# A change to a kernel

A Trainium2 kernel in raw Bass. Each change is traced through the code before it is run; then its result is given, and at the end why.

## The inputs

From the reference program:

~~~python
D_MODEL = 1024
BATCH = 1
SEQ = 1024
DEPTH = 1
DEC_BATCH = 8
DEC_SEQ = 16
PAST_LEN = 512
CHUNK = 64
RET_HEADS = 4
RET_DK = 128
RET_DV = 128
ROPE_BASE = 10000.0
ATT_HEADS = 4
ATT_HEAD_DIM = 128
IDX_HEADS = 8
IDX_DIM = 64
TOPK_MAX = 256
Q_BLOCK = 128
NUM_BUCKETS = 32
MAX_DISTANCE = 128
N_GROUPS = 4
EXPERTS_PER_GROUP = 8
N_EXPERTS = N_GROUPS * EXPERTS_PER_GROUP
TOP_E = 2
D_EXPERT = 256
ROW_BLOCK = 128
EPS = 1e-6
NEG_INF = -1e30
RET_WIDTH = RET_HEADS * RET_DV
ATT_WIDTH = ATT_HEADS * ATT_HEAD_DIM
MIX_WIDTH = RET_WIDTH + ATT_WIDTH
PROJ_SIZES = (RET_HEADS * RET_DK, RET_HEADS * RET_DK, RET_WIDTH, RET_WIDTH, ATT_WIDTH, ATT_WIDTH, ATT_WIDTH, IDX_HEADS * IDX_DIM, IDX_DIM, IDX_HEADS)
N_PROJ = 2 * RET_HEADS * RET_DK + 2 * RET_WIDTH + 3 * ATT_WIDTH + IDX_HEADS * IDX_DIM + IDX_DIM + IDX_HEADS
kernel_name = 'hybrid_retention_dsa_hmoe_stream'
_drawn_inputs = setup_inputs
def setup_inputs(seed: int = 0) -> dict:
    key = jax.random.key(seed)
    ks = jax.random.split(key, 20)
    f32 = jnp.float32
    def nrm(k, shape, scale):
        return jax.random.normal(k, shape, f32) * scale
    return {
        'x_prompt': nrm(ks[0], (BATCH, SEQ, D_MODEL), 1.0),
        'x_sample': nrm(ks[1], (DEC_BATCH, DEC_SEQ, D_MODEL), 1.0),
        'cache_attn_k': nrm(ks[2], (DEPTH, DEC_BATCH, PAST_LEN, ATT_HEADS, ATT_HEAD_DIM), 1.0),
        'cache_attn_v': nrm(ks[3], (DEPTH, DEC_BATCH, PAST_LEN, ATT_HEADS, ATT_HEAD_DIM), 1.0),
        'cache_idx_k': nrm(ks[4], (DEPTH, DEC_BATCH, PAST_LEN, IDX_DIM), 1.0),
        'state_ret': nrm(ks[5], (DEPTH, DEC_BATCH, RET_HEADS, RET_DK, RET_DV), 1.0),
        'rel_bias': nrm(ks[6], (NUM_BUCKETS, ATT_HEADS), 0.1),
        'g_mix': 1.0 + nrm(ks[7], (DEPTH, D_MODEL), 0.01),
        'w_in': nrm(ks[8], (DEPTH, D_MODEL, N_PROJ), D_MODEL ** -0.5),
        'g_ret': 1.0 + nrm(ks[9], (DEPTH, RET_WIDTH), 0.01),
        'w_out': nrm(ks[10], (DEPTH, MIX_WIDTH, D_MODEL), MIX_WIDTH ** -0.5),
        'g_ffn': 1.0 + nrm(ks[11], (DEPTH, D_MODEL), 0.01),
        'w_group': nrm(ks[12], (DEPTH, D_MODEL, N_GROUPS), D_MODEL ** -0.5),
        'b_group': nrm(ks[13], (DEPTH, N_GROUPS), 0.01),
        'w_expert_router': nrm(ks[14], (DEPTH, D_MODEL, N_GROUPS, EXPERTS_PER_GROUP), D_MODEL ** -0.5),
        'b_expert_router': nrm(ks[15], (DEPTH, N_GROUPS, EXPERTS_PER_GROUP), 0.01),
        'w_gate': nrm(ks[16], (DEPTH, N_EXPERTS, D_MODEL, D_EXPERT), D_MODEL ** -0.5),
        'w_up': nrm(ks[17], (DEPTH, N_EXPERTS, D_MODEL, D_EXPERT), D_MODEL ** -0.5),
        'w_down': nrm(ks[18], (DEPTH, N_EXPERTS, D_EXPERT, D_MODEL), D_EXPERT ** -0.5),
        'g_final': 1.0 + nrm(ks[19], (D_MODEL,), 0.01),
    }
def setup_inputs(seed=0):
    import zlib
    import numpy as np
    out = dict(_drawn_inputs(seed))
    spreads = {}
    factors = {'rel_bias': 4.443,
     'b_group': 5.485,
     'b_expert_router': 11.05,
     'g_final': 181.986,
     'g_ret': 4.652,
     'g_ffn': 2.695}
    for name, (base, spread) in spreads.items():
        noise = np.random.default_rng([zlib.crc32(name.encode()), seed]).standard_normal(out[name].shape)
        drawn = base * np.exp(spread * noise) if base else spread * noise
        out[name] = __import__('jax').numpy.asarray(drawn.astype(out[name].dtype))
    for name, factor in factors.items():
        out[name] = (out[name] * factor).astype(out[name].dtype)
    return out
~~~

## The kernel

This version passes the check below. Parts that the changes do not touch are left out, as marked.

~~~python
import math
from contextlib import ExitStack
import numpy as np
import concourse.bass as bass
from concourse import mybir
F32 = mybir.dt.float32
I32 = mybir.dt.int32
F32R = mybir.dt.float32r
ALU = mybir.AluOpType
ACT = mybir.ActivationFunctionType
AX = mybir.AxisListType.X
P = 128
D = 1024
# ... lines 14 to 16 left out
T = TP + 1
# ... lines 18 to 22 left out
NG, EPG = 4, 8
NE = NG * EPG
DE = 256
NOVER = 17
NBLK = NE + NOVER
EPS = 1e-6
NEG = -1e30
# ... lines 30 to 32 left out
SCORES = [P * (b + 1) for b in range(FIRST_B, TP)] + [PAST + P]
NSC = len(SCORES)
WORDS = 53200
EXPERT_W = 2 * KD * DE + 2 * D
HEAD_W = 2 * P + 6
BY_DVE, BY_ACT = (0, 1, 2), (3, 4, 5, 6)
# ... lines 39 to 43 left out
def decays():
    return (1.0 - np.exp2(-5.0 - np.arange(RH))).astype(np.float64)
def const_table():
    i = np.arange(P)
    blk = (i[None, :] // NS) == (i[:, None] // NS)
    parts = {
        "ident": np.eye(P),
        "rows_b": (i[:, None] // NS) == np.arange(NB)[None, :],
        "same": blk,
        "other": np.where(blk, 0, NEG),
        "rep16": (i[:, None] < NS) & ((i[None, :] % NS) == i[:, None]),
        "thr_sign": np.tile([SCORES[j] - 2 * topk(j) + 1.5 for j in BY_ACT], (P, 1)),
        "before": i[:, None] < i[None, :],
        "ones": np.ones((P, P)),
# ... lines 58 to 64 stand in the diff
    at, n = {}, 0
    for k, a in parts.items():
        at[k] = (n, n + a.shape[1])
        n += a.shape[1]
    return np.concatenate([a.astype(np.float32) for a in parts.values()], 1), at
def head_tables():
    i = np.arange(P)
# ... lines 72 to 74 left out
    return np.concatenate([np.concatenate([
        np.where(dif >= 0, kd * x ** -(i[:, None] + 1.0), 0),
        np.where((dif >= 0) & blk, kd * x ** -(i[:, None] % NS + 1.0), 0),
        np.stack([kd * x ** (P - 1.0 - i), kd * x ** (NS - 1.0 - i % NS), x ** (i + 1.0), x ** (i % NS + 1.0),
                  np.full(P, x ** P), np.full(P, x ** NS)], 1)], 1) for x in decays()], 1).astype(np.float32)
def rotary_tables():
    half = P // 2
    inv = np.float32(10000.0) ** (-np.arange(half, dtype=np.float32) / np.float32(half))
    pos = np.concatenate([np.arange(SEQ), np.tile(PAST + np.arange(NS), NB)]).astype(np.float32)
    ang = (pos[:, None] * inv[None, :]).astype(np.float32).astype(np.float64)
    cos, sin = np.cos(ang), np.concatenate([-np.sin(ang), np.sin(ang)], 1)
    return [np.ascontiguousarray(a.reshape(T, P, -1).transpose(1, 0, 2)).astype(np.float32) for a in (cos, sin)]
def bucket_onehot():
    rel = np.arange(-255, 128)
    nb = BUCKETS // 2
    exact = nb // 2
    n = np.abs(rel)
    nf = np.maximum(n, 1).astype(np.float32)
    far = exact + (np.log(nf / np.float32(exact)) / np.float32(math.log(MAXDIST / exact)) * np.float32(nb - exact)).astype(np.int32)
    b = np.where(rel > 0, nb, 0) + np.where(n < exact, n, np.minimum(far, nb - 1))
    return np.pad((b[None, :] == np.arange(BUCKETS)[:, None]).astype(np.float32), ((0, 0), (0, 1)))
CONST, CAT = const_table()
LATE = CAT["before"][0]
# ... lines 98 to 100 left out
def build(nc, i_, o_):
    ctx = ExitStack()
    with ctx:
# ... lines 104 to 106 left out
        def bank(n, start=0, width=512):
            return psum[:, 512 * n + start:512 * n + start + width]
        def sem(name):
            return ctx.enter_context(nc.semaphore(name))
        top, places = [0], []
        def place(at, words, pattern=None, dtype=F32, **kw):
            places.append(at)
            a = nc.alloc_sbuf_tensor_at(f"place{len(places)}", [P, words], dtype, offset=arena_at + 4 * at, align_bytes=4)[:, :]
            return a.rearrange(pattern, **kw) if pattern else a
        def take(words, pattern=None, **kw):
            top[0] += words
            return place(top[0] - words, words, pattern, **kw)
        def take_rounded(words, pattern=None, **kw):
            return take(words, pattern, dtype=F32R, **kw)
# ... lines 121 to 124 left out
        def C(name):
            start, end = CAT[name]
            return cst[:, start:end] if start < LATE else cst_late[:, start - LATE:end - LATE]
# ... lines 128 to 145 left out
        mark_hi = top[0]
        top[0] = mark_mix
# ... lines 148 to 154 left out
        top[0] = mark_hi
# ... lines 156 to 160 left out
        top[0] = mark_hi + KD * 648
# ... lines 162 to 176 left out
        top[0] = mark_mix + 4 * NTOK + KD * 512
        qkT = [take(2 * P) for _ in range(2)]
        assert top[0] <= mark
        top[0] = mark_hi
        w_hi, w_lo = (take_rounded(KD * 512, "p (k n) -> p k n", k=KD) for _ in range(2))
# ... lines 182 to 194 left out
        w4_first = place(mark_mix + 4 * NTOK, KD * 384, "p (k n) -> p k n", k=KD)
        top[0] = mark_hi
        w4_hi, w4_lo = (take_rounded(KD * 384, "p (k n) -> p k n", k=KD) for _ in range(2))
        w4_raw = place(mark_hi + KD * 384, KD * 384, "p (k n) -> p k n", k=KD)
# ... lines 199 to 203 left out
        prob = [take(D) for _ in range(2)]
        probT_at = top[0]
        probT = [take(D, "p (s q) -> p s q", s=8) for _ in range(2)]
# ... lines 207 to 209 left out
        tie_count = [place(probT_at + D * n, D) for n in range(2)]
        last_reached = [place(probT_at + sum(SCORES[:j]) // 4, n // 4).bitcast(mybir.dt.uint8) for j, n in enumerate(SCORES)]
        w_out = place(mark_h, 8 * D, "p (c n) -> p c n", c=8)
        w_out_lo = place(mark_h, 8 * D, "p (c n) -> p c n", F32R, c=8)
        g_ffn = place(mark_h + 8 * D, D)
        mixT_lo = place(mark_mix, 8 * NTOK, "p (c n) -> p c n", F32R, c=8)
# ... lines 216 to 223 stand in the diff
        slots = take(2 * T, "p (j t) -> p j t", j=2).bitcast(I32)
        gates = take(2 * T, "p (j t) -> p j t", j=2)
        block_frames = take(NBLK).bitcast(I32)
        over_meta = take(NOVER + 1).bitcast(I32)
        mark_route = top[0]
        h2 = [take(D) for _ in range(2)]
        h2T = [take(D, "p (k n) -> p k n", k=KD) for _ in range(2)]
        mix_hi = [take_rounded(D, "p (c n) -> p c n", c=8) for _ in range(2)]
        w_route = take(KD * 36, "p (k n) -> p k n", k=KD)
        b_route = take(36)
# ... lines 234 to 249 stand in the diff
        w_dn = [place(a + 2 * KD * DE, 2 * D, "p (k n) -> p k n", k=2) for a in w_up_at]
        top[0] = mark_route
        x_rows = [take(D) for _ in range(2)]
        xT = [take(D, "p (k n) -> p k n", k=KD) for _ in range(2)]
        silu6, hid = ([take(DE) for _ in range(2)] for _ in range(2))
        hidT = [take(DE, "p (k n) -> p k n", k=2) for _ in range(2)]
        y_rows = [take(D) for _ in range(2)]
        frames_now = [take(1).bitcast(I32) for _ in range(2)]
        top[0] = mark_h
        y_in = [[take(D) for _ in range(2)] for _ in range(2)]
        out_rows, sq7 = ([take(D) for _ in range(2)] for _ in range(2))
        g_final = take(D)
        ssq7, rstd7 = take(T), take(T)
        assert top[0] <= mark
        back_to(mark)
        consts_in = sem("consts_in")
        x_landed = [sem(f"x_landed{n}") for n in range(3)]
        w_idx_in, small_in = sem("w_idx_in"), sem("small_in")
        ssq_done, ms_done, rstd_done, h_done, tr_done, hT_done = (sem(n) for n in ("ssq_done", "ms_done", "rstd_done", "h_done", "tr_done", "hT_done"))
        proj1_done, proj1_read = sem("proj1_done"), sem("proj1_read")
        pool_set, zeroed = sem("pool_set"), sem("zeroed")
        bias_ps, bias_vec_done, bias_out, bias_in = sem("bias_ps"), sem("bias_vec_done"), sem("bias_out"), sem("bias_in")
        both_same, both_cross, iq_zero_done = sem("both_same"), sem("both_cross"), sem("iq_zero_done")
        idx_out = sem("idx_out")
        idx_done, relu_done, acc_done = sem("idx_done"), sem("relu_done"), sem("acc_done")
        dve = sem("dve")
        low_done, hi_done, lo_done = sem("low_done"), sem("hi_done"), sem("lo_done")
        pair_in = [sem(f"pair_in{n}") for n in range(2)]
        w_raw_in, w_hi_done, w_lo_done = sem("w_raw_in"), sem("w_hi_done"), sem("w_lo_done")
        rot_in, head_in = sem("rot_in"), [sem(f"head_in{n}") for n in range(2)]
        pivot_done, signs_done, search_done, ret_done = (sem(n) for n in (
            "pivot_done", "signs_done", "search_done", "ret_done"))
        (proj_done, proj_rot, proj_copied, rot_done, kdec_done, vzero_done, qzero_done, gate_done, qkT_ps, qkT_done,
         sc_ps, sc_done, o_ps, o_done, u_ps, state_done, var_done, sd_done, on_done, mix_ps, mix_done) = (sem(n) for n in (
            "proj_done", "proj_rot", "proj_copied", "rot_done", "kdec_done", "vzero_done", "qzero_done", "gate_done", "qkT_ps", "qkT_done",
            "sc_ps", "sc_done", "o_ps", "o_done", "u_ps", "state_done", "var_done", "sd_done", "on_done", "mix_ps", "mix_done"))
        s_old_in, s_new_out, state_out, s_new_done = sem("s_old_in"), sem("s_new_out"), sem("state_out"), sem("s_new_done")
        silu_done = sem("silu_done")
# ... lines 288 to 294 left out
        expert_out = nc.dram_tensor("expert_out", (NBLK * P, D), F32).ap()
        h2_dram = nc.dram_tensor("normed_frames", (NTOK, D), F32).ap()
# ... lines 297 to 304 left out
        def key_tiles(b):
            return b + 1 if b < TP else 5
        def groups_before(i):
            return sum(GROUPS[:i])
# ... lines 309 to 314 stand in the diff
        def stand(engine):
            engine.sem_inc(stood, 1)
        def after(engine, semaphore, value):
            if not isinstance(value, int) or value > 0:
# ... lines 319 to 327 left out
        class Order:
            def __init__(self):
                self.base, self.n = 0, 0
            def link(self, v, instruction):
# ... lines 332 to 334 left out
        stood = sem("stood")
        w_att_in, kv_out, v_used = (sem(n) for n in ("w_att_in", "kv_out", "v_used"))
        cache_in = [sem(f"cache_in{n}") for n in range(RING)]
        kth_add, masks_done = sem("kth_add"), sem("masks_done")
        (pj_done, pj_read, kt_ps, kt_done, qz4_done, lg_ps, lm_done, nb_done, ex_done, rs_done, pn_done, tp_ps, tp_read, ov_ps, ov_read,
         kc_ps, kc_done) = (sem(n) for n in ("pj_done", "pj_read", "kt_ps", "kt_done", "qz4_done", "lg_ps", "lm_done", "nb_done",
# ... lines 341 to 346 stand in the diff
        y_out = [sem(f"y_out{n}") for n in range(2)]
        now_done, x6_ps, xT_done, gu_ps, silu6_done, hid_done, hid_ps, hidT_done, dn_ps, y_act, y_dve = (sem(n) for n in (
            "now_done", "x6_ps", "xT_done", "gu_ps", "silu6_done", "hid_done", "hid_ps", "hidT_done", "dn_ps", "y_act", "y_dve"))
        w_over_in, x_over_in, over_out = sem("w_over_in"), sem("x_over_in"), sem("over_out")
        g_final_in, x2_done, ssq7_done, ms7_done, rstd7_done, out_done = (sem(n) for n in (
            "g_final_in", "x2_done", "ssq7_done", "ms7_done", "rstd7_done", "out_done"))
        y7_in = [sem(f"y7_in{n}") for n in range(2)]
        y7_out = [sem(f"y7_out{n}") for n in range(2)]
        w_out_in, route_in = sem("w_out_in"), sem("route_in")
        h2_out = [sem(f"h2_out{n}") for n in range(2)]
        (wo_ps, x1_done, ssq5_done, ms5_done, rstd5_done, h2_done, h2tr_ps, h2T_done, rt_ps, rt_done) = (sem(n) for n in (
            "wo_ps", "x1_done", "ssq5_done", "ms5_done", "rstd5_done", "h2_done", "h2tr_ps", "h2T_done", "rt_ps", "rt_done"))
        block = ctx.enter_context(nc.Block())
        @block.sync
        def _(sp):
# ... lines 362 to 366 left out
            for t in range(8):
# ... lines 368 to 370 left out
                if t == 2:
                    for to, c0, n in ((0, COL["iq"], 512), (512, COL["ik"], ID), (576, COL["ik"], ID + IH)):
                        sp.dma_start(w_idx[:, :, to:to + n], w_in[:, :, c0:c0 + n]).then_inc(w_idx_in, 16)
# ... lines 374 to 386 left out
            def load_attention_weights(h, to):
                for m, n in enumerate(("aq", "ak", "av")):
                    sp.dma_start(to[:, :, m * P:(m + 1) * P], w_in[:, :, COL[n] + h * P:COL[n] + (h + 1) * P]).then_inc(w_att_in, 16)
# ... lines 390 to 393 left out
            sp.dma_start(bias_dram, bias_vec[0:AH, :].unsqueeze(1).broadcast_to([AH, P, 3 * P])).then_inc(bias_out, 16)
# ... lines 395 to 407 left out
            sp.dma_start(expert_out[NE * P:, :].rearrange("(n p) d -> p n d", p=P),
                         v_zero.rearrange("p b c -> p (b c)").unsqueeze(1).broadcast_to([P, NOVER, D])).then_inc(fill_out, 16)
# ... lines 410 to 462 left out
            sp.dma_start(w_route[:, :, 0:NG], i_["w_group"][0].rearrange("(p k) n -> p k n", k=KD)).then_inc(route_in, 16)
            sp.dma_start(w_route[:, :, NG:], i_["w_expert_router"][0].rearrange("(p k) g e -> p k (g e)", k=KD)).then_inc(route_in, 16)
            sp.dma_start(cst_late, i_["const"][:, LATE:]).then_inc(route_in, 16)
            sp.dma_start(b_route[:, 0:NG], i_["b_group"][0:1, :].partition_broadcast(P).rearrange("p a n -> p (a n)")).then_inc(route_in, 16)
            sp.dma_start(b_route[:, NG:], i_["b_expert_router"][0:1].rearrange("a g e -> a (g e)").partition_broadcast(P).rearrange("p a n -> p (a n)")).then_inc(route_in, 16)
# ... lines 468 to 472 left out
                sp.dma_start(h2_dram[t * P:(t + 1) * P, :], h2[t % 2]).then_inc(h2_out[t % 2], 16)
            def load_expert(e, m, landed):
                sp.dma_start(w_gu[m][:, 0], i_["w_gate"][0, e].rearrange("(p k) n -> p k n", k=KD)).then_inc(landed, 16)
                sp.dma_start(w_gu[m][:, 1], i_["w_up"][0, e].rearrange("(p k) n -> p k n", k=KD)).then_inc(landed, 16)
                sp.dma_start(w_dn[m], i_["w_down"][0, e].rearrange("(p k) n -> p k n", k=2)).then_inc(landed, 16)
            sp.wait_ge(wo_ps, T)
            sp.wait_ge(h2_done, T)
            for e in range(4):
                load_expert(e, e, w6_in[e])
            def store(e, m):
                sp.wait_ge(y_act, e + 1)
                sp.wait_ge(y_dve, e + 1)
                stand(sp)
                sp.dma_start(expert_out[bass.ts(e, P), :], y_rows[m % 2]).then_inc(y_out[m % 2], 16)
            with sp.Fori(1, NE // 4) as q:
                for m in range(4):
# ... lines 489 to 492 left out
                    sp.dma_start(w_gu[m][:, 0], w_g.rearrange("a (p k) n -> p (a k) n", k=KD)).then_inc(w6_in[m], 16)
                    sp.dma_start(w_gu[m][:, 1], w_u.rearrange("a (p k) n -> p (a k) n", k=KD)).then_inc(w6_in[m], 16)
                    sp.dma_start(w_dn[m], w_d.rearrange("a (p k) n -> p (a k) n", k=2)).then_inc(w6_in[m], 16)
# ... lines 496 to 498 left out
            n_over = sp.value_load(over_meta[0:1, NOVER:NOVER + 1], min_val=0, max_val=NOVER)
            with sp.Fori(0, NOVER) as i:
                with sp.If(i < n_over):
# ... lines 502 to 511 left out
                    sp.dma_start(expert_out[bass.ts(i + NE, P), :], y_rows[0]).then_inc(over_out, 16)
# ... lines 513 to 522 left out
        def _(pool):
# ... lines 524 to 526 left out
            def move_lows(n):
                tiles = query_tiles(n)
                for c in range(4):
# ... lines 530 to 532 left out
                    pool.dma_start(iq_pair[64:128, tiles[0]:tiles[-1] + 1, 2 * c, :], low[0:64]).then_inc(pair_in[c % 2], 16)
                    pool.dma_start(iq_pair[0:64, tiles[0]:tiles[-1] + 1, 2 * c + 1, :], low[64:128]).then_inc(pair_in[c % 2], 16)
# ... lines 535 to 541 left out
            for k in range(KD):
                pool.tensor_tensor(hT_lo[:, k, :], hT[:, k, :], hT_hi[:, k, :], ALU.subtract).then_inc(lo_done, 1)
# ... lines 544 to 550 left out
            with pool.Fori(0, RH // 2) as pair:
                for x in range(2 * T + 1):
                    n, t, m, b = 2 * T * pair + x, x % T, x // T, x % 2
                    if x < 2 * T:
# ... lines 555 to 557 left out
                        pool.tensor_tensor(qk_rot[b], qk_c[b], qk_s[b], ALU.add).then_inc(rot_done, 1)
# ... lines 559 to 567 left out
                        if t == TP:
# ... lines 569 to 573 left out
                            pool.tensor_tensor(v_zero, v_rows[b].unsqueeze(1).broadcast_to([P, NB, P]),
                                               C("rows_b").unsqueeze(2).broadcast_to([P, NB, P]), ALU.mult).then_inc(vzero_done, 1)
# ... lines 576 to 579 left out
            pool.tensor_tensor(pivot, kth_bits, neg_i, ALU.add).then_inc(kth_add, 1)
            pool.wait_ge(search_done, 3)
            pool.tensor_tensor(stays, kth_bits, stays, ALU.add).then_inc(kth_add, 1)
# ... lines 583 to 609 left out
            def fetch(t):
                if t >= 2:
                    pool.wait_ge(x2_done, 2 * (t - 1))
                for j in range(2):
                    pool.indirect_dma_start(y_in[j][t % 2], None, expert_out, bass.IndirectOffsetOnAxis(ap=slots[:, j, t:t + 1], axis=0)).then_inc(y7_in[t % 2], 16)
# ... lines 615 to 621 left out
        def _(act):
# ... lines 623 to 627 left out
            def projected(n):
                tiles = query_tiles(n)
                for c in range(5):
                    g = 5 * n + c
                    act.wait_ge(proj1_done, g + 1)
                    if c < 4:
                        if n == 2:
                            nc.scalar.copy(iqT_s[:, c, :], bank(4 + g % 4, 2 * P, P))
                        got = bank(4 + g % 4, 0, P * len(tiles)).rearrange("p (j c) -> p j c", j=len(tiles))
# ... lines 637 to 729 left out
            def attention(h, w_from, last_head=False):
# ... lines 731 to 735 left out
                for g in range(12):
                    act.wait_ge(pj_done, 12 * h + g + 1)
                    to = aqT[:, 384 * g:384 * g + 384] if g < 3 else akv[:, g - 3, :]
                    nc.scalar.copy(to, bank(g % 4, 0, 384 if g < 3 else 2 * P)).then_inc(pj_read, 1)
# ... lines 740 to 748 left out
                for i in range(T + 1):
                    if i < 4:
                        cached_columns(2 * i)
                    if i < T:
                        act.wait_ge(nb_done, T * h + i + 1)
                        w = P * key_tiles(ORDER[i])
                        nc.scalar.activation(prob[i % 2][:, 0:w], prob[i % 2][:, 0:w], ACT.Exp,
# ... lines 756 to 779 left out
            for t in range(T + 1):
# ... lines 781 to 786 left out
                if t + 2 < T:
                    high_mix(t + 2)
                if t >= 1:
                    act.wait_ge(h2tr_ps, t)
# ... lines 791 to 800 stand in the diff
                nc.scalar.copy(xT[m % 2], bank(2, 0, D).rearrange("p (k n) -> p k n", k=KD)).then_inc(xT_done, 1)
            def gate_silu(e, m):
                act.wait_ge(gu_ps, e + 1)
                after(act, hid_done, e - 1)
# ... lines 805 to 824 left out
            n_over = act.value_load(over_meta[0:1, NOVER:NOVER + 1], min_val=0, max_val=NOVER)
            with act.Fori(0, NOVER) as i:
# ... lines 827 to 836 left out
        def _(v):
            order = Order()
            v.wait_ge(consts_in, 32)
            def norm(t):
                v.wait_ge(ssq_done, t + 1)
                nc.vector.tensor_scalar(ssq[:, t:t + 1], ssq[:, t:t + 1], 1.0 / D, EPS, ALU.mult, ALU.add).then_inc(ms_done, 1)
# ... lines 843 to 846 left out
            def columns(t):
                v.wait_ge(tr_done, t + 1)
                for m in range(2):
                    nc.vector.tensor_tensor(hT[:, 4 * m:4 * m + 4, t * P:(t + 1) * P],
                                            bank(2 * (t % 2) + m).rearrange("p (k n) -> p k n", k=4),
                                            g_mix[:, 4 * m:4 * m + 4].unsqueeze(2).broadcast_to([P, 4, P]), ALU.mult).then_inc(hT_done, 1)
            def lows(n):
                tiles = query_tiles(n)
                for c in range(5):
                    g = 5 * n + c
                    v.wait_ge(proj1_read, g + 1)
                    if c < 4:
# ... lines 859 to 861 left out
                        got = bank(4 + g % 4, 0, P * len(tiles)).rearrange("p (j c) -> p j c", j=len(tiles))
# ... lines 863 to 900 left out
            nc.vector.tensor_scalar(bias_vec[0:AH, :], bank(4, 0, 384)[0:AH, :], bank(4, 0, 1)[0:AH, :], P ** 0.5,
                                    ALU.subtract, ALU.mult).then_inc(bias_vec_done, 1)
            v.wait_ge(proj1_read, 15 + T)
            order.link(v, nc.vector.tensor_scalar(iw, ik_rows[:, :, ID:ID + IH], IH ** -0.5, None, ALU.mult))
            for u, (j, h) in enumerate(passes):
# ... lines 906 to 911 left out
                else:
                    v.wait_ge(acc_done, u)
                    nc.vector.scalar_tensor_tensor(sc, relu[u % 2][:, 0:n], w, sc, ALU.mult, ALU.add).then_inc(acc_done, 1)
# ... lines 915 to 954 left out
            with v.Fori(0, RH // 2) as pair:
                order.base = before + LINKS_PER_PAIR * pair
                for step in range(2 * T + 2):
# ... lines 958 to 984 left out
                    if step in (0, T):
                        for c in range(4):
                            v.wait_ge(w_hi_done, 8 * pair + 4 * (step // T) + c + 1)
                            nc.vector.tensor_tensor(w_lo[:, 2 * c:2 * c + 2, :], w_raw[:, 2 * c:2 * c + 2, :],
                                                    w_hi[:, 2 * c:2 * c + 2, :].bitcast(F32), ALU.subtract).then_inc(w_lo_done, 1)
                    if searches:
                        count_above(BY_DVE[:2])
                    if step >= 2:
# ... lines 993 to 999 left out
                        elif t < TP:
                            v.wait_ge(state_done, 2 * TP * pair + TP * m + t)
                            nc.vector.scalar_tensor_tensor(state[b], state[1 - b], cdec[m][:, 0:1],
                                                           bank(2, 0, P), ALU.mult, ALU.add).then_inc(state_done, 1)
                        else:
                            v.wait_ge(s_old_in, 32 * pair + 16 * m + 16)
                            nc.vector.scalar_tensor_tensor(s_old.rearrange("p b c -> p (b c)"), s_old.rearrange("p b c -> p (b c)"),
                                                           cdec[m][:, 1:2], bank(2, 0, NB * P), ALU.mult, ALU.add).then_inc(s_new_done, 1)
# ... lines 1008 to 1013 left out
                        nc.vector.tensor_scalar(inv_sd[b][:, 0:1], mv[b][:, 1:2], EPS, None, ALU.add).then_inc(var_done, 1)
# ... lines 1015 to 1034 left out
            def low_weights(h, w_from):
                for c in range(4):
                    v.wait_ge(w_hi_done, 4 * RH + 4 * h + c + 1)
                    nc.vector.tensor_tensor(w4_lo[:, 2 * c:2 * c + 2, :], w_from[:, 2 * c:2 * c + 2, :],
                                            w4_hi[:, 2 * c:2 * c + 2, :].bitcast(F32), ALU.subtract).then_inc(w_lo_done, 1)
# ... lines 1040 to 1062 left out
            def attention(h, first=False, last_head=False):
# ... lines 1064 to 1070 left out
                for i in range(T + 2):
                    if i < T:
# ... lines 1073 to 1078 left out
                        nc.vector.tensor_tensor_reduce(prob[i % 2][:, 0:w], logit_banks(b), mask(b), 1.0, -3e38, ALU.add, ALU.max,
# ... lines 1080 to 1082 left out
                    if i >= 2:
                        b = ORDER[i - 2]
                        v.wait_ge(ov_ps, T * h + i - 1)
                        nc.vector.tensor_scalar(mixT[:, bass.ds(h + RH, 1), b * P:(b + 1) * P], bank(7, 0, P).unsqueeze(1), 1.0, None,
                                                ALU.mult).then_inc(ov_read, 1)
                    if i < T:
                        v.wait_ge(ex_done, T * h + i + 1)
                        nc.vector.reciprocal(inv_sum[i % 2], row_sum[i % 2]).then_inc(rs_done, 1)
                        v.wait_ge(rs_done, T * h + i + 1)
                        nc.vector.tensor_scalar(prob[i % 2][:, 0:w], prob[i % 2][:, 0:w], inv_sum[i % 2], None, ALU.mult).then_inc(pn_done, 1)
                    if last_head and i >= 3:
                        c = i - 3
                        v.wait_ge(w_hi_done, 4 * RH + 4 * AH + c + 1)
                        nc.vector.tensor_tensor(w_out_lo[:, c, :], w_out[:, c, :], w_out_hi[:, c, :].bitcast(F32), ALU.subtract).then_inc(w_lo_done, 1)
# ... lines 1097 to 1102 left out
            v.wait_ge(kv_out, 64 * AH)
            def low_mix(t):
                v.wait_ge(mix_hi_done, t + 1)
                nc.vector.tensor_tensor(mixT_lo[:, :, t * P:(t + 1) * P], mixT[:, :, t * P:(t + 1) * P], mix_hi[t % 2].bitcast(F32),
# ... lines 1107 to 1112 stand in the diff
                    n = t // 3
                    v.wait_ge(x_landed[n], 48 + (32 if n == 2 else 16))
                    nc.vector.tensor_tensor(x1[:, t, :], bank(2 * (t % 2), 0, D), x1[:, t, :], ALU.add).then_inc(x1_done, 1)
                    if t + 2 < T:
                        low_mix(t + 2)
                    v.wait_ge(ssq5_done, t + 1)
                    nc.vector.tensor_scalar(ssq5[:, t:t + 1], ssq5[:, t:t + 1], 1.0 / D, EPS, ALU.mult, ALU.add).then_inc(ms5_done, 1)
# ... lines 1120 to 1123 left out
                    nc.vector.scalar_tensor_tensor(h2[t % 2], x1[:, t, :], rstd5[:, t:t + 1], g_ffn, ALU.mult, ALU.mult).then_inc(h2_done, 1)
                if t >= 2:
                    s = t - 2
                    if s == 0:
# ... lines 1128 to 1204 stand in the diff
            L(v, nc.vector.tensor_copy(over_meta[:, NOVER:NOVER + 1], e_incl[:, NE - 1:NE]))
            v.wait_ge(frames_ps, 1)
            nc.vector.tensor_copy(block_frames, bank(6, 0, NBLK)).then_inc(frames_done, 1)
            def hidden_columns(e, m):
# ... lines 1209 to 1215 left out
            def rows_out(e, m, free):
# ... lines 1217 to 1219 left out
                nc.vector.tensor_scalar(y_rows[m % 2][:, 512:D], bank(7), 1.0, None, ALU.mult).then_inc(y_dve, 1)
# ... lines 1221 to 1224 left out
            def step(e, q, m):
                first = isinstance(e, int) and e == 0
                if not first:
                    hidden_columns(e - 1, m - 1)
                hidden(e, m)
                if not first:
# ... lines 1231 to 1234 left out
            n_over = v.value_load(over_meta[0:1, NOVER:NOVER + 1], min_val=0, max_val=NOVER)
            with v.Fori(0, NOVER) as i:
# ... lines 1237 to 1241 left out
            for t in range(T + 1):
                if t < T:
                    v.wait_ge(y7_in[t % 2], 32 * (t // 2 + 1))
                    for j in range(2):
                        nc.vector.scalar_tensor_tensor(x1[:, t, :], y_in[j][t % 2], gates[:, j, t:t + 1], x1[:, t, :], ALU.mult, ALU.add).then_inc(x2_done, 1)
# ... lines 1247 to 1253 left out
                if t < T:
                    v.wait_ge(ssq7_done, t + 1)
                    nc.vector.tensor_scalar(ssq7[:, t:t + 1], ssq7[:, t:t + 1], 1.0 / D, EPS, ALU.mult, ALU.add).then_inc(ms7_done, 1)
        @block.tensor
        def _(pe):
# ... lines 1259 to 1301 left out
            for u, (j, h) in enumerate(passes):
# ... lines 1303 to 1305 left out
                to = 2 * (u % 2)
# ... lines 1307 to 1389 left out
            with pe.Fori(0, AH) as h:
# ... lines 1391 to 1424 left out
                def logits(b):
# ... lines 1426 to 1431 left out
                    for c in range(0, (b + 1) * P, 512):
                        end = min(c + 512, (b + 1) * P)
# ... lines 1434 to 1474 left out
                for i in range(T + 2):
# ... lines 1476 to 1487 left out
                    if i < 4:
                        turn_cached(2 * i + 1)
                    if i >= 2:
                        values(i - 2)
# ... lines 1492 to 1497 stand in the diff
                    if t >= 2:
                        pe.wait_ge(x1_done, t - 1)
                    pe.wait_ge(mix_lo_done, t + 1)
                    for m in range(2):
                        for c in range(8):
                            if t == m == 0:
                                pe.wait_ge(w_lo_done, 4 * RH + 4 * AH + c + 1)
                            cols, to = slice(512 * m, 512 * m + 512), bank(2 * (t % 2) + m)
                            nc.tensor.matmul(to, mix_hi[t % 2][:, c, :], w_out_hi[:, c, cols], start=c == 0, stop=False)
                            nc.tensor.matmul(to, mix_hi[t % 2][:, c, :], w_out_lo[:, c, cols], start=False, stop=False)
                            last = nc.tensor.matmul(to, mixT_lo[:, c, t * P:(t + 1) * P], w_out_hi[:, c, cols], start=False, stop=c == 7)
# ... lines 1509 to 1517 left out
                if t >= 2:
                    s = t - 2
                    if s:
                        pe.wait_ge(rt_done, s)
                    else:
                        pe.wait_ge(route_in, 80)
                    pe.wait_ge(h2T_done, s + 1)
# ... lines 1525 to 1538 stand in the diff
                after(pe, xT_done, e)
                for k in range(KD):
                    last = nc.tensor.transpose(bank(2, k * P, P), x_rows[m % 2].rearrange("p (d k) -> p k d", k=KD)[:, k, :], ident)
                last.then_inc(x6_ps, 1)
# ... lines 1543 to 1566 left out
            def step(e, q, m):
# ... lines 1568 to 1570 left out
                pe.wait_ge(w6_in[m], 48 * q + 48)
# ... lines 1572 to 1603 left out
~~~

## The check

Each version is built for the chip and then run in the instruction-level simulator with its race detector on. The run must end, and the outputs must be finite and agree with the reference within bounds. A version can fail by a data race, a semaphore race, a deadlock, NaN or inf, wrong values, a read of memory that it has not written, or a refusal by the build. The simulator fills memory that was never written with NaN and refuses most reads of bytes that still belong to an earlier tile.

## Change 1, to the kernel above

~~~diff
--- before.py
+++ after.py
@@ -58,7 +58,7 @@
         "rev_g": np.tile(NG - np.arange(NG), (P, 1)),
         "rev_e": np.tile(NE - np.arange(NE), (P, 1)),
         "thr": np.tile(P * (1.0 + np.arange(8)), (P, 1)),
-        "blocks": np.tile(np.arange(NBLK), (P, 1)),
+        "blocks": np.tile(np.arange(NBLK + 1), (P, 1)),
         "column": np.tile(i, (P, 1)),
         "frame": i[:, None] + P * np.arange(T)[None, :],
     }
@@ -216,8 +216,9 @@
         top[0] = mark
         w_out_hi = take_rounded(8 * D, "p (c n) -> p c n", c=8)
         top[0] = mark + EXPERT_W
-        t_e = [take(T * NE, "p (t n) -> p t n", t=T) for _ in range(7)]
-        at_block = take(2 * T * NBLK, "p (j t n) -> p j t n", j=2, t=T)
+        left_at = top[0]
+        e_left, e_try, picked, picked_pe = (take(T * NE, "p (t n) -> p t n", t=T) for _ in range(4))
+        hot, weighed = (take(2 * T * NE, "p (j t n) -> p j t n", j=2, t=T) for _ in range(2))
         assert top[0] <= mark_hi, (top[0], mark_hi)
         top[0] = mark_hi
         x1 = take(T * D, "p (t d) -> p t d", t=T)
@@ -234,16 +235,20 @@
         cst_late = take(CONST.shape[1] - LATE)
         route = take(T * 36, "p (t n) -> p t n", t=T)
         ssq5, rstd5 = take(T), take(T)
-        t_small = [take(T) for _ in range(16)]
+        t_small = [take(T) for _ in range(9)]
+        top_logit, first, rank, main, beyond = (take(2 * T, "p (j t) -> p j t", j=2) for _ in range(5))
         t_g = [take(T * NG, "p (t n) -> p t n", t=T) for _ in range(5)]
         picks = take((T + 1) * NE, "p (t n) -> p t n", t=T + 1)
         e_cnt, e_blk, e_incl, e_base = (take(NE) for _ in range(4))
         t_thr = take(NE * 8, "p (e n) -> p e n", e=NE)
         t_blk = take(NOVER * NE, "p (b e) -> p b e", b=NOVER)
-        slot_bits = take(4 * T, "p (m j t) -> p m j t", m=2, j=2).bitcast(I32)
+        row_bits, block_bits = (take(2 * T, "p (j t) -> p j t", j=2).bitcast(I32) for _ in range(2))
         slots_f, slot_row, slot_block = (take(2 * T, "p (j t) -> p j t", j=2) for _ in range(3))
         back_to(mark)
-        at_row = [place(mark_route + 2 * D + n * T * P, T * P, "p (t n) -> p t n", t=T) for n in range(2)]
+        at_block = place(left_at, 2 * T * (NBLK + 1), "p (j t n) -> p j t n", F32R, j=2, t=T)
+        def at_row(j, t):
+            tile, c = divmod(T * j + t, 8)
+            return mixT_lo[:, c, tile * P:(tile + 1) * P]
         w_up_at = [mark_h + EXPERT_W * n for n in range(3)] + [mark]
         assert mark_h + 3 * EXPERT_W <= mark
         w_gu = [place(a, 2 * KD * DE, "p (m k n) -> p m k n", m=2, k=KD) for a in w_up_at]
@@ -309,6 +314,7 @@
         def logit_banks(b, start=0, width=None):
             return bank(3 if b == TP else 2 * (b % 2), start, width or P * key_tiles(b))
         GROUPS_PER_HEAD = sum(GROUPS)
+        PARTS = ((0, 4), (4, 7), (7, T))
         TURNED = (5, 4)
         def mask(b):
             return mask_small[b] if b < FIRST_B else score[b - FIRST_B]
@@ -341,6 +347,7 @@
                                             "ex_done", "rs_done", "pn_done", "tp_ps", "tp_read", "ov_ps", "ov_read", "kc_ps", "kc_done"))
         lg8, fill_out = sem("lg8"), sem("fill_out")
         exp_ready, exp_done, picks_done, rank_ps, slots_done = (sem(n) for n in ("exp_ready", "exp_done", "picks_done", "rank_ps", "slots_done"))
+        rows_done = sem("rows_done")
         mix_hi_done, mix_lo_done, frames_ps, frames_done = (sem(n) for n in ("mix_hi_done", "mix_lo_done", "frames_ps", "frames_done"))
         w6_in = [sem(f"w6_in{n}") for n in range(4)]
         x6_in = [sem(f"x6_in{n}") for n in range(2)]
@@ -791,10 +798,12 @@
                     if t >= 3:
                         act.wait_ge(rt_ps, t - 2)
                     nc.scalar.copy(h2T[(t - 1) % 2], bank(4, 0, D).rearrange("p (k n) -> p k n", k=KD)).then_inc(h2T_done, 1)
-            act.wait_ge(exp_ready, 1)
-            nc.scalar.activation(t_g[1], t_g[0], ACT.Exp).then_inc(exp_done, 1)
-            act.wait_ge(exp_ready, 2)
-            nc.scalar.activation(t_small[6], t_small[5], ACT.Exp).then_inc(exp_done, 1)
+                for x, (start, end) in enumerate(PARTS):
+                    if t == min(end + 1, T):
+                        act.wait_ge(exp_ready, 2 * x + 1)
+                        nc.scalar.activation(t_g[1][:, start:end], t_g[0][:, start:end], ACT.Exp).then_inc(exp_done, 1)
+                        act.wait_ge(exp_ready, 2 * x + 2)
+                        nc.scalar.activation(t_small[6][:, start:end], t_small[5][:, start:end], ACT.Exp).then_inc(exp_done, 1)
             def turn_in(e, m):
                 act.wait_ge(x6_ps, e + 1)
                 after(act, gu_ps, e - 1)
@@ -1107,6 +1116,65 @@
                                         ALU.subtract).then_inc(mix_lo_done, 1)
             low_mix(0)
             low_mix(1)
+            L = order.link
+            tt, ts = nc.vector.tensor_tensor, nc.vector.tensor_scalar
+            g_max, g_sum, g_inv, p_top, g_first, gap, ex, denom, share = t_small
+            def choose(x, start, end):
+                n, tiles = end - start, slice(start, end)
+                def wide(a, width):
+                    return a.unsqueeze(2).broadcast_to([P, n, width])
+                def each(a, width):
+                    return a.unsqueeze(1).broadcast_to([P, n, width])
+                v.wait_ge(rt_done, end)
+                if x == 0:
+                    L(v, nc.vector.memset(picks[:, 0, :], 0.0))
+                g_log, e_log = route[:, tiles, 0:NG], route[:, tiles, NG:]
+                L(v, nc.vector.reduce_max(g_max[:, tiles], g_log, AX))
+                tt(t_g[0][:, tiles], g_log, wide(g_max[:, tiles], NG), ALU.subtract).then_inc(exp_ready, 1)
+                v.wait_ge(exp_done, 2 * x + 1)
+                L(v, nc.vector.reduce_sum(g_sum[:, tiles], t_g[1][:, tiles], AX))
+                L(v, nc.vector.reciprocal(g_inv[:, tiles], g_sum[:, tiles]))
+                L(v, tt(t_g[2][:, tiles], t_g[1][:, tiles], wide(g_inv[:, tiles], NG), ALU.mult))
+                L(v, nc.vector.reduce_max(p_top[:, tiles], t_g[2][:, tiles], AX))
+                L(v, tt(t_g[3][:, tiles], t_g[2][:, tiles], wide(p_top[:, tiles], NG), ALU.is_equal))
+                L(v, tt(t_g[3][:, tiles], t_g[3][:, tiles], each(C("rev_g"), NG), ALU.mult))
+                L(v, nc.vector.reduce_max(g_first[:, tiles], t_g[3][:, tiles], AX))
+                L(v, tt(t_g[4][:, tiles], each(C("rev_g"), NG), wide(g_first[:, tiles], NG), ALU.is_equal))
+                L(v, ts(t_g[4][:, tiles], t_g[4][:, tiles], 1.0, -NEG, ALU.subtract, ALU.mult))
+                L(v, tt(e_left[:, tiles].rearrange("p t (g e) -> p t g e", g=NG), e_log.rearrange("p t (g e) -> p t g e", g=NG),
+                        t_g[4][:, tiles].unsqueeze(3).broadcast_to([P, n, NG, EPG]), ALU.add))
+                for j in range(2):
+                    L(v, nc.vector.reduce_max(top_logit[:, j, tiles], e_left[:, tiles], AX))
+                    L(v, tt(e_try[:, tiles], e_left[:, tiles], wide(top_logit[:, j, tiles], NE), ALU.is_equal))
+                    L(v, tt(e_try[:, tiles], e_try[:, tiles], each(C("rev_e"), NE), ALU.mult))
+                    L(v, nc.vector.reduce_max(first[:, j, tiles], e_try[:, tiles], AX))
+                    L(v, tt(hot[:, j, tiles], each(C("rev_e"), NE), wide(first[:, j, tiles], NE), ALU.is_equal))
+                    if j == 0:
+                        L(v, nc.vector.scalar_tensor_tensor(e_left[:, tiles], hot[:, 0, tiles], 2 * NEG, e_left[:, tiles], ALU.mult, ALU.add))
+                tt(gap[:, tiles], top_logit[:, 1, tiles], top_logit[:, 0, tiles], ALU.subtract).then_inc(exp_ready, 1)
+                L(v, tt(picked[:, tiles], hot[:, 0, tiles], hot[:, 1, tiles], ALU.add))
+                for t in range(start, end):
+                    L(v, tt(picks[:, t + 1, :], picks[:, t, :], picked[:, t, :], ALU.add))
+                nc.vector.tensor_copy(picked_pe[:, tiles], picked[:, tiles]).then_inc(picks_done, 1)
+                L(v, ts(main[:, :, tiles], first[:, :, tiles], -float(P), float(P * NE), ALU.mult, ALU.add))
+                v.wait_ge(exp_done, 2 * x + 2)
+                L(v, ts(denom[:, tiles], ex[:, tiles], 1.0, None, ALU.add))
+                L(v, nc.vector.reciprocal(share[:, tiles], denom[:, tiles]))
+                L(v, tt(gates[:, 0, tiles], share[:, tiles], p_top[:, tiles], ALU.mult))
+                L(v, tt(gates[:, 1, tiles], gates[:, 0, tiles], ex[:, tiles], ALU.mult))
+            def ranks(x, start, end):
+                n, tiles = end - start, slice(start, end)
+                v.wait_ge(rank_ps, x + 1)
+                got = bank(7, start * NE, n * NE).rearrange("p (t n) -> p t n", t=n).unsqueeze(1).broadcast_to([P, 2, n, NE])
+                L(v, tt(weighed[:, :, tiles], hot[:, :, tiles], got, ALU.mult))
+                L(v, nc.vector.reduce_sum(rank[:, :, tiles], weighed[:, :, tiles], AX))
+                L(v, nc.vector.tensor_copy(row_bits[:, :, tiles], rank[:, :, tiles]))
+                L(v, ts(row_bits[:, :, tiles], row_bits[:, :, tiles], P - 1, None, ALU.bitwise_and))
+                L(v, nc.vector.tensor_copy(slot_row[:, :, tiles], row_bits[:, :, tiles]))
+                for j in range(2):
+                    for t in range(start, end):
+                        last = ts(at_row(j, t), C("column"), slot_row[:, j, t:t + 1], C("frame")[:, t:t + 1], ALU.is_equal, ALU.mult)
+                last.then_inc(rows_done, 1)
             for t in range(T + 2):
                 if t < T:
                     v.wait_ge(wo_ps, t + 1)
@@ -1128,77 +1196,31 @@
                         v.wait_ge(route_in, 80)
                     v.wait_ge(rt_ps, s + 1)
                     nc.vector.tensor_tensor(route[:, s, :], bank(6, 0, 36), b_route, ALU.add).then_inc(rt_done, 1)
-            def wide(a, n):
-                return a.unsqueeze(2).broadcast_to([P, T, n])
-            def each(a, n):
-                return a.unsqueeze(1).broadcast_to([P, T, n])
-            L = order.link
-            tt, ts = nc.vector.tensor_tensor, nc.vector.tensor_scalar
-            g_log, e_log = route[:, :, 0:NG], route[:, :, NG:]
-            g_max, g_sum, g_inv, p_top, g_first, gap, ex, denom, share = t_small[0:9]
-            v.wait_ge(rt_done, T)
-            L(v, nc.vector.reduce_max(g_max, g_log, AX))
-            tt(t_g[0], g_log, wide(g_max, NG), ALU.subtract).then_inc(exp_ready, 1)
-            v.wait_ge(exp_done, 1)
-            L(v, nc.vector.reduce_sum(g_sum, t_g[1], AX))
-            L(v, nc.vector.reciprocal(g_inv, g_sum))
-            L(v, tt(t_g[2], t_g[1], wide(g_inv, NG), ALU.mult))
-            L(v, nc.vector.reduce_max(p_top, t_g[2], AX))
-            L(v, tt(t_g[3], t_g[2], wide(p_top, NG), ALU.is_equal))
-            L(v, tt(t_g[3], t_g[3], each(C("rev_g"), NG), ALU.mult))
-            L(v, nc.vector.reduce_max(g_first, t_g[3], AX))
-            L(v, tt(t_g[4], each(C("rev_g"), NG), wide(g_first, NG), ALU.is_equal))
-            L(v, ts(t_g[4], t_g[4], 1.0, -NEG, ALU.subtract, ALU.mult))
-            L(v, tt(t_e[0].rearrange("p t (g e) -> p t g e", g=NG), e_log.rearrange("p t (g e) -> p t g e", g=NG),
-                    t_g[4].unsqueeze(3).broadcast_to([P, T, NG, EPG]), ALU.add))
-            tops, firsts, hots = (t_small[9], t_small[10]), (t_small[11], t_small[12]), (t_e[1], t_e[2])
-            for j in range(2):
-                L(v, nc.vector.reduce_max(tops[j], t_e[0], AX))
-                L(v, tt(t_e[3], t_e[0], wide(tops[j], NE), ALU.is_equal))
-                L(v, tt(t_e[3], t_e[3], each(C("rev_e"), NE), ALU.mult))
-                L(v, nc.vector.reduce_max(firsts[j], t_e[3], AX))
-                L(v, tt(hots[j], each(C("rev_e"), NE), wide(firsts[j], NE), ALU.is_equal))
-                if j == 0:
-                    L(v, nc.vector.scalar_tensor_tensor(t_e[0], hots[0], 2 * NEG, t_e[0], ALU.mult, ALU.add))
-            tt(gap, tops[1], tops[0], ALU.subtract).then_inc(exp_ready, 1)
-            L(v, tt(t_e[4], hots[0], hots[1], ALU.add))
-            L(v, nc.vector.memset(picks[:, 0, :], 0.0))
-            for t in range(T):
-                L(v, tt(picks[:, t + 1, :], picks[:, t, :], t_e[4][:, t, :], ALU.add))
-            nc.vector.tensor_copy(t_e[5], t_e[4]).then_inc(picks_done, 1)
-            v.wait_ge(exp_done, 2)
-            L(v, ts(denom, ex, 1.0, None, ALU.add))
-            L(v, nc.vector.reciprocal(share, denom))
-            L(v, tt(gates[:, 0, :], share, p_top, ALU.mult))
-            L(v, tt(gates[:, 1, :], gates[:, 0, :], ex, ALU.mult))
-            v.wait_ge(rank_ps, 1)
+                    for x, (start, end) in enumerate(PARTS):
+                        if s == end - 1:
+                            choose(x, start, end)
+                            if end == T:
+                                ranks(x, start, end)
+                        if s == end < T:
+                            ranks(x, start, end)
+            v.wait_ge(rank_ps, len(PARTS))
             L(v, nc.vector.tensor_copy(e_cnt, bank(5, 0, NE)))
             L(v, tt(t_thr, e_cnt.unsqueeze(2).broadcast_to([P, NE, 8]), C("thr").unsqueeze(1).broadcast_to([P, NE, 8]), ALU.is_gt))
             L(v, nc.vector.reduce_sum(e_blk, t_thr, AX))
             L(v, nc.vector.tensor_tensor_scan(e_incl, e_blk, e_blk, 0.0, ALU.add, ALU.max))
             L(v, tt(e_base, e_incl, e_blk, ALU.subtract))
             L(v, ts(e_base, e_base, float(NE - 1), float(P), ALU.add, ALU.mult))
-            rank, beyond, main = t_small[13], t_small[14], t_small[15]
-            for j in range(2):
-                L(v, tt(t_e[6], hots[j], bank(7, 0, T * NE).rearrange("p (t n) -> p t n", t=T), ALU.mult))
-                L(v, nc.vector.reduce_sum(rank, t_e[6], AX))
-                L(v, tt(t_e[6], hots[j], each(e_base, NE), ALU.mult))
-                L(v, nc.vector.reduce_sum(beyond, t_e[6], AX))
-                L(v, ts(main, firsts[j], -float(P), float(P * NE), ALU.mult, ALU.add))
-                L(v, tt(beyond, beyond, main, ALU.subtract))
-                L(v, nc.vector.scalar_tensor_tensor(beyond, rank, float(P), beyond, ALU.is_ge, ALU.mult))
-                L(v, tt(main, main, rank, ALU.add))
-                L(v, tt(slots_f[:, j, :], main, beyond, ALU.add))
+            L(v, tt(weighed, hot, e_base.unsqueeze(1).unsqueeze(1).broadcast_to([P, 2, T, NE]), ALU.mult))
+            L(v, nc.vector.reduce_sum(beyond, weighed, AX))
+            L(v, tt(beyond, beyond, main, ALU.subtract))
+            L(v, nc.vector.scalar_tensor_tensor(beyond, rank, float(P), beyond, ALU.is_ge, ALU.mult))
+            L(v, tt(slots_f, main, rank, ALU.add))
+            L(v, tt(slots_f, slots_f, beyond, ALU.add))
             L(v, nc.vector.tensor_copy(slots, slots_f))
-            L(v, ts(slot_bits[:, 0], slots, P - 1, None, ALU.bitwise_and))
-            L(v, ts(slot_bits[:, 1], slots, P.bit_length() - 1, None, ALU.logical_shift_right))
-            nc.vector.tensor_copy(slot_row, slot_bits[:, 0])
-            L(v, nc.vector.tensor_copy(slot_block, slot_bits[:, 1]))
-            blocks_of_all = C("blocks").unsqueeze(1).unsqueeze(1).broadcast_to([P, 2, T, NBLK])
-            L(v, tt(at_block, slot_block.unsqueeze(3).broadcast_to([P, 2, T, NBLK]), blocks_of_all, ALU.is_equal))
-            for j in range(2):
-                tt(at_block[:, j], at_block[:, j], wide(C("frame"), NBLK), ALU.mult)
-                tt(at_row[j], wide(slot_row[:, j, :], P), each(C("column"), P), ALU.is_equal).then_inc(slots_done, 1)
+            L(v, ts(block_bits, slots, P.bit_length() - 1, None, ALU.logical_shift_right))
+            L(v, nc.vector.tensor_copy(slot_block, block_bits))
+            tt(at_block, slot_block.unsqueeze(3).broadcast_to([P, 2, T, NBLK + 1]),
+               C("blocks").unsqueeze(1).unsqueeze(1).broadcast_to([P, 2, T, NBLK + 1]), ALU.is_equal).then_inc(slots_done, 1)
             L(v, tt(t_blk, e_incl.unsqueeze(1).broadcast_to([P, NOVER, NE]), C("blocks")[:, 0:NOVER].unsqueeze(2).broadcast_to([P, NOVER, NE]), ALU.is_le))
             L(v, nc.vector.reduce_sum(t_thr.rearrange("p e n -> p (e n)")[:, 0:NOVER], t_blk, AX))
             L(v, ts(over_meta[:, 0:NOVER], t_thr.rearrange("p e n -> p (e n)")[:, 0:NOVER], float(NE - 1), None, ALU.min))
@@ -1492,6 +1514,14 @@
                     if i < 4:
                         cached_logits(2 * i)
             pe.wait_ge(w_out_in, 32)
+            def expert_ranks(x, start, end):
+                pe.wait_ge(picks_done, x + 1)
+                to = bank(7, start * NE, (end - start) * NE)
+                nc.tensor.matmul(to, C("before"), picked_pe[:, start:end, :], start=True, stop=False)
+                last = nc.tensor.matmul(to, C("ones"), picks[:, start:end, :], start=False, stop=True)
+                if end == T:
+                    last = nc.tensor.matmul(bank(5, 0, NE), C("ones"), picks[:, T, :], start=True, stop=True)
+                last.then_inc(rank_ps, 1)
             pe.wait_ge(ov_read, T * AH)
             for t in range(T + 2):
                 if t < T:
@@ -1525,14 +1555,15 @@
                     for k in range(KD):
                         last = nc.tensor.matmul(bank(6, 0, 36), h2T[s % 2][:, k, :], w_route[:, k, :], start=k == 0, stop=k == KD - 1)
                     last.then_inc(rt_ps, 1)
-            pe.wait_ge(picks_done, 1)
-            nc.tensor.matmul(bank(7, 0, T * NE), C("before"), t_e[5], start=True, stop=False)
-            nc.tensor.matmul(bank(7, 0, T * NE), C("ones"), picks[:, 0:T, :], start=False, stop=True)
-            nc.tensor.matmul(bank(5, 0, NE), C("ones"), picks[:, T, :], start=True, stop=True).then_inc(rank_ps, 1)
+                    for x, (start, end) in enumerate(PARTS):
+                        if s == end < T:
+                            expert_ranks(x, start, end)
+            expert_ranks(len(PARTS) - 1, *PARTS[-1])
+            pe.wait_ge(rows_done, len(PARTS))
+            pe.wait_ge(slots_done, 1)
             for j in range(2):
-                pe.wait_ge(slots_done, j + 1)
                 for t in range(T):
-                    last = nc.tensor.matmul(bank(6, 0, NBLK), at_row[j][:, t, :], at_block[:, j, t, :], start=j == t == 0, stop=j == 1 and t == T - 1)
+                    last = nc.tensor.matmul(bank(6, 0, NBLK + 1), at_row(j, t), at_block[:, j, t, :], start=j == t == 0, stop=j == 1 and t == T - 1)
             last.then_inc(frames_ps, 1)
             def turn_rows(e, m, landed, value):
                 pe.wait_ge(landed, value)
~~~

### Trace

1. The hunks, in the diff's order:
 - "blocks" grows from NBLK = 49 to 50 columns.
 - The arena at `mark + EXPERT_W` now holds `e_left, e_try, picked, picked_pe, hot, weighed`; it held `t_e` and `at_block`.
 - The small tables change: `t_small` is 9 wide, there are [P,2,T] pairs, and the bit buffers are split.
 - `at_block` becomes an F32R alias at `left_at`; `at_row` becomes slices of `mixT_lo`.
 - `PARTS = ((0,4),(4,7),(7,T))` and the semaphore `rows_done` are added.
 - The ScalarE exponentials move into the tile loop.
 - VectorE gets `choose` and `ranks`, called inside the tile loop; most of the old tail block is removed.
 - TensorE gets `expert_ranks` into banks 7 and 5, called in the loop for the first two parts and after it for the last; the frames matmul writes 50 columns of bank 6.

2. Constants. `NE = 32` and `DE = 256`. `xT` holds D words split by k = KD and `bank(2, k * P, P)` steps through them, so KD = 8. T = TP + 1. `for t in range(8)` in the first loop and "frame" as `P * np.arange(T)` fit T = 9 (1024 prompt rows plus 128 sample rows). `CONST.shape[1] - LATE` sizes `cst_late`, so the 50th column of "blocks" has its space, and `cst_late` is loaded under `route_in`. `C("blocks")[:, 0:NOVER]` is unaffected.

3. Arena size. Before: 7·288 + 882 = 2898 words. After: 4·288 + 2·576 = 2304 words. It shrinks, so `assert top[0] <= mark_hi` keeps holding. `at_block` needs 2·9·50 = 900 words from `left_at`, inside the 2304.

4. `at_block` aliases `e_left`, `e_try`, `picked` and the first 36 words of `picked_pe`. Does TensorE still read `picked_pe` when `at_block` is written? The write comes after `v.wait_ge(rank_ps, len(PARTS))`, and the third `last.then_inc(rank_ps, 1)` follows every matmul that reads `picked_pe`. The Trainium skill's TensorE page states that MATMULs complete in program order, so that alias is closed.

5. `at_row(j, t)` uses index 9j + t, from 0 to 17: tile 0 to 2, c 0 to 7. `ranks(0)` runs at s = 4, thus t = 6, after `v.wait_ge(wo_ps, t + 1)` with value 7. It writes indices 0..3 (tile 0) and 9..12 (tile 1). TensorE read those `mixT_lo` columns at t = 0 and 1. Indices 16 and 17 are in tile 2 and come in `ranks(2)`. The later `low_mix` calls write other tiles. The slices are dead by then. Whether the early expert loads at `mark_h` meet `mark_mix` depends on marks in left-out lines.

6. ScalarE and VectorE handshake. The exponentials run at ScalarE's t = 5, 8 and 9. VectorE calls `choose` at s = 3, 6, 8, thus t = 5, 8, 10. At t = 5, `exp_ready` 1 comes from `choose(0)`, which needs `rt_done` 4, thus `rt_ps` 4 from TensorE's t = 5. That needs `h2T_done` 4, which ScalarE gave at its t = 4. `exp_done` 1 then lets VectorE go on to `exp_ready` 2. No printed wait closes a cycle here. For x = 2, ScalarE has given its last `h2T_done` earlier in the same iteration, so no cycle there either.

7. TensorE calls `expert_ranks(0)` at s = 4, t = 6, behind `picks_done` 1, which VectorE gives at its t = 5. `ranks(0)` waits for `rank_ps` 1 at VectorE's t = 6. The second call waits for `picks_done` 2, issued after `ranks(0)` was read out and linked, so bank 7 is not read while it is rewritten. `start=True` at each part clears the bank's written bits, but each group has ended and its data stays.

8. The arena against its neighbour. The lines are `top[0] = mark`, `w_out_hi = take_rounded(8 * D, ...)`, `top[0] = mark + EXPERT_W`, `left_at = top[0]`. `EXPERT_W = 2 * KD * DE + 2 * D` = 4096 + 2048 = 6144 words, while `w_out_hi` covers 8·1024 = 8192. So `left_at` is word 6144 of `w_out_hi`, exactly the start of c = 6. By words from `mark`: `e_left` 6144..6432, `e_try` to 6720, `picked` to 7008, `picked_pe` to 7296, `hot` to 7872, `weighed` to 8448. Does the last read of `w_out_hi` come before the first write there? The old code wrote `t_e` only after `v.wait_ge(rt_done, T)`, when all nine tiles had been multiplied. The new first write is in `choose(0)`.

9. First write, by hand. At VectorE's t = 5 the engine has passed `v.wait_ge(wo_ps, t + 1)` = 6, which covers output tiles 0..5. Then s = 3 gives `rt_done` 4 and calls `choose(0, 0, 4)`. Its `tt(e_left[:, tiles]...)` writes words 6144..6272 of `w_out_hi`, which are c = 6, columns 0..127.

10. The reader. TensorE at t = 6 runs `matmul(to, mix_hi[t % 2][:, c, :], w_out_hi[:, c, cols], ...)` and `matmul(to, mixT_lo..., w_out_hi[:, c, cols], ...)` for c = 6 and m = 0, the same bytes. Its printed waits are `x1_done` ≥ 5 and `mix_lo_done` ≥ 7. VectorE gave both before `choose(0)`: the fifth `x1_done` at t = 4, and `low_mix(6)` at t = 4.

11. Does another wait put the t = 6 matmuls before that write? Inside `choose(0)` the waits ahead of `e_left` are `rt_done` 4 and `exp_done` 1. ScalarE gives `exp_done` 1 at its t = 5, whose printed prerequisite is `h2tr_ps` 5, met in TensorE's t = 5. `high_mix(7)` fills `mix_hi[1]`, whose previous user is tile 5. VectorE waits for `wo_ps` 7 only at its t = 6, after `choose(0)`. Nothing printed orders the pair in either direction. The Trainium skill's overview says the engines run independently and meet only through semaphores.

12. Later tiles are certain to suffer. TensorE's t = 8 waits for `x1_done` 7, which VectorE gives at t = 6, after `choose(0)` has written `e_left`, `e_try`, `hot` and `picked`. Tile 8 is then multiplied by logits and one-hot rows in place of part of `w_out` rows c = 6 and 7. Finite but wrong sums follow in `x1`.

13. Remaining places. The frames matmul has both operands F32R. Frame numbers up to 1151 need 11 significant bits; the Trainium skill does not say how many float32r keeps. Bank 6's 50 columns are written after `slots_done`, which follows the last router read by `rt_done` 9. These do not come before step 9.

14. Weighing. The unordered pair of steps 9 to 11, the VectorE write of `e_left` against TensorE reads of `w_out_hi[:, 6, :]` for tile 6, is met in the tile loop with the race detector on. The wrong values of step 12 are certain too. The forecast is a data race in SBUF.

Verdict before the run: it fails with a data race (chance of passing: 3 in 100).

### Result

The version failed with a data race.

~~~text
RaceCondition: Single-core race (core 0)
WRITE(place149_197) without proper synchronization with prior op READ(place148_196) which is PE instruction #3890, but this WRITE is only synchronized with PE instructions through #3869.
Prior Instruction I-8313 :  PE Matmult out=[dt.float32@psum_set:[[4096, 128], [1, 512]]] in=[dt.float32r@place148_196_set+6144:[[8192, 128], [1, 512]], dt.float32r@place147_195_set+7680:[[9216, 128], [1, 128]]] start_tensor_calc=False stop_tensor_calc=False tile_size=(128, 128) tile_position=(0, 0) 
Current Instruction I-5131 : DVE TensorTensor wait:S[dve]>=380 out=[dt.float32@place149_197_set:[[288, 128], [1, 128]]] in=[dt.float32@place169_217_set+4:[[324, 128], [36, 4], [1, 32]], dt.float32@place190_238_set:[[36, 128], [1, 16], [0, 8]]] op=AluOpType.add  update:S[dve]++1
~~~

## Trying a fix

Steps 8 to 11 found it: I-5131 writes place149, `e_left`, while Matmult #3890 reads place148, `w_out_hi`, from word 6144; DVE knows PE only through #3869. The early tables need dead columns, and expert loads 1 and 2, also over `mixT_lo`, must await `frames_ps`.

~~~diff
--- before.py
+++ after.py
@@ -218,7 +218,8 @@
         top[0] = mark + EXPERT_W
         left_at = top[0]
-        e_left, e_try, picked, picked_pe = (take(T * NE, "p (t n) -> p t n", t=T) for _ in range(4))
-        hot, weighed = (take(2 * T * NE, "p (j t n) -> p j t n", j=2, t=T) for _ in range(2))
-        assert top[0] <= mark_hi, (top[0], mark_hi)
+        early = place(mark_mix, 8 * NTOK, "p (c n) -> p c n", c=8)[:, :, 3 * P:3 * P + T * NE]
+        e_left, e_try, picked, picked_pe = (early[:, c, :].rearrange("p (t n) -> p t n", t=T) for c in range(4))
+        hot, weighed = (early[:, c:c + 2, :].rearrange("p j (t n) -> p j t n", t=T) for c in (4, 6))
+        assert left_at + 2 * T * (NBLK + 1) <= mark_hi, (left_at, mark_hi)
         top[0] = mark_hi
         x1 = take(T * D, "p (t d) -> p t d", t=T)
@@ -485,5 +486,7 @@
             sp.wait_ge(wo_ps, T)
             sp.wait_ge(h2_done, T)
-            for e in range(4):
+            for e in (0, 3, 1, 2):
+                if e == 1:
+                    sp.wait_ge(frames_ps, 1)
                 load_expert(e, e, w6_in[e])
             def store(e, m):
~~~

The tables occupy columns 384 to 671 of each `mixT_lo` row, dead at `wo_ps` 6, while `at_row` ends at column 383. `frames_ps` holds back the loads over both. `at_block` keeps 900 words at `left_at`, written after the projection. The new risks are an unprinted scratch buffer in the same columns, the row stride of `hot` and `weighed`, and float32r frame numbers; the waits show no cycle, so a pass is more likely than not. Chance of passing: 72 in 100.

The patched version passed the check.

The run confirms that the two hunks together pass; the patched version was not run on a chip. The patch cures the race on `w_out_hi` and keeps the early routing. The hold on experts 1 and 2 rests on a guess at the left-out value of `mark_mix`, and no run tested it alone. It gives up the overlap of those loads with routing. Moving `at_row` alone out of the expert buffers would not make that hold needless, because the patch puts the early tables in `mixT_lo` too.

## Why change 1 failed

Where two engines use the same bytes and at least one of them writes, waits, directly or through a chain, must order the two accesses. Here TensorE's last read of the weights had to come before VectorE's first write of the tables. The passing kernel had the same overlap with `t_e`. There `v.wait_ge(wo_ps, t + 1)` at t = 8, passed before the first write of `t_e`, protected it, because all output matmuls were over by then.

The second hunk follows the same rule. A load into bytes that hold `at_row` has to wait until the frames matmuls have read them. `wo_ps` and `h2_done` do not cover those reads.

A chip would be harmed: tile 8 waits for `x1_done` 7, which VectorE issues after `choose(0)`, so it always multiplies by overwritten weights (not run).

The trace in hindsight. The forecast was right. Steps 8 to 11 decided it, and they hold. Step 11 rests partly on a left-out line for where TensorE gives `h2tr_ps` 5.

Step 12's wrong values come from the same overlap, which the patched version does not have. Step 5 left open whether expert loads meet the `at_row` slices in `mixT_lo`. The patched version holds experts 1 and 2 behind `sp.wait_ge(frames_ps, 1)`, so the question no longer arises for it. The failing version likely had that second race, but no run showed it. Step 13's doubt about float32r is met in the simulator only: the patched version keeps both operands F32R, which settles nothing about a chip.

To carry over. When work is moved from after a loop into it, add up the words of every scratch buffer it writes and check that the last use, read or write, of whatever held those words before is still ordered before the earlier write.
